# A change to a kernel

A Trainium2 kernel in raw Bass. Each change is traced through the code before it is run; then its result is given, and at the end why.

## The inputs

From the reference program:

~~~python
D_MODEL = 2048
BATCH = 1
SEQ = 256
DEPTH = 2
S5_WIDTH = D_MODEL // 4
S5_GROUP = 16
S5_GROUPS = S5_WIDTH // S5_GROUP
S5_STATE = 64
HEAD_DIM = 64
ATTN_HEADS = 8
ATTN_KV_HEADS = 2
ATTN_WIDTH = ATTN_HEADS * HEAD_DIM
IDX_HEADS = 4
IDX_DIM = 64
TOPK_MAX = 256
Q_BLOCK = 128
SSD_WIDTH = D_MODEL // 2
SSD_HEAD_DIM = 64
SSD_HEADS = SSD_WIDTH // SSD_HEAD_DIM
SSD_GROUPS = 2
SSD_STATE = 128
SSD_CONV = 4
SSD_CHUNK = 128
SSD_XBC = SSD_WIDTH + 2 * SSD_GROUPS * SSD_STATE
MEM_LEN = 256
MEM_HEADS = 4
MEM_WIDTH = MEM_HEADS * HEAD_DIM
N_BRANCH = 4
ROPE_THETA = 500000.0
ROPE_DIM = HEAD_DIM // 4
DEEPNORM_ALPHA = (2 * DEPTH) ** 0.25
DEEPNORM_BETA = (8 * DEPTH) ** -0.25
LN_EPS = 1e-5
RMS_EPS = 1e-5
IN_WIDTH = sum(w for _, w in SPLITS)
kernel_name = "hybrid_s5_dsa_ssd_deepnorm"
~~~

The reference program's inputs, by name, type and shape:

~~~text
x: float32 [1, 256, 2048]
mem: float32 [1, 256, 2048]
positions: int32 [1, 256]
w_in: float32 [2, 2048, 13908]
b_gate: float32 [2, 8192]
s5_lam_re: float32 [2, 32, 64]
s5_lam_im: float32 [2, 32, 64]
s5_log_dt: float32 [2, 32]
s5_b_re: float32 [2, 32, 64, 16]
s5_b_im: float32 [2, 32, 64, 16]
s5_c_re: float32 [2, 32, 16, 64]
s5_c_im: float32 [2, 32, 16, 64]
s5_d: float32 [2, 32, 16]
s5_w_glu: float32 [2, 512, 512]
s5_b_glu: float32 [2, 512]
ssd_conv_w: float32 [2, 4, 1536]
ssd_conv_b: float32 [2, 1536]
ssd_dt_bias: float32 [2, 16]
ssd_a_log: float32 [2, 16]
ssd_d: float32 [2, 16]
ssd_norm_g: float32 [2, 1024]
mem_w_kv: float32 [2, 2048, 512]
w_br_s5: float32 [2, 512, 2048]
w_br_attn: float32 [2, 512, 2048]
w_br_ssd: float32 [2, 1024, 2048]
w_br_mem: float32 [2, 256, 2048]
w_out: float32 [2, 2048, 2048]
ln_g: float32 [2, 2048]
ln_b: float32 [2, 2048]
~~~

## The kernel

This version passes the check below. Parts that the changes do not touch are left out, as marked.

~~~python
import math
from contextlib import ExitStack
import numpy as np
import concourse.bass as bass
from concourse import mybir
F32 = mybir.dt.float32
I32 = mybir.dt.int32
ALU = mybir.AluOpType
ACT = mybir.ActivationFunctionType
AX = mybir.AxisListType
P = 128
D = 2048
SEQ = 256
DEPTH = 2
KT = D // P
MT = SEQ // P
BANK = 512
S5W, G5, H5, P5 = 512, 32, 16, 64
PAIRS = G5 // 2
Q5 = 4
C5 = SEQ // Q5
HD = 64
AH, AKV, IH = 8, 2, 4
TOPK = 64
SSDW, SSDH, SSDN, SSDG = 1024, 16, 128, 2
XBC = SSDW + 2 * SSDG * SSDN
XT = XBC // P
CONV = 4
MEMH = 4
NB = 4
ROPE = 16
THETA = 500000.0
ALPHA = (2 * DEPTH) ** 0.25
LN_EPS = 1e-5
RMS_EPS = 1e-5
IDX_SCALE = (IH ** -0.5) * (HD ** -0.5)
ATT_SCALE = HD ** -0.5
MASKED = -1e30
TAKEN = -3e38
GELU_C = math.sqrt(2.0 / math.pi)
ROUND = 12582912.0
TWO_PI = (6.28125, 0.0019340515136718750, 1.2556659146e-06)
PI_LO = 3.1415925
UNIT = KT * P
KB = (S5W + AH * HD + SSDW + MEMH * HD) // P
SLOT = KB * P
NSLOT = 3
ROPED = AH + AKV + IH + 1
C_V = ROPED * HD
C_IW = C_V + AKV * HD
C_DT = C_IW + IH
TOKW = C_DT + SSDH
SMALL = TOKW - 2 * BANK
PARAMS = (('lre', PAIRS), ('lim', PAIRS), ('ldt', PAIRS), ('bre', PAIRS * H5), ('bim', PAIRS * H5),
          ('cre', PAIRS * H5), ('cim', PAIRS * H5), ('dsk', PAIRS), ('bglu', S5W // P), ('cw', XT * CONV),
          ('cb', XT), ('dtb', SSDH), ('alog', SSDH), ('dh', SSDH), ('ng', SSDW // P), ('bg', KT * NB))
PW = sum(n for _, n in PARAMS)
PO = {}
_o = 0
for _n, _w in PARAMS:
    PO[_n] = (_o, _o + _w)
    _o += _w
STREAM = ([('u5', i) for i in range(4)] + [('small', 0)] + [('xbc', i) for i in range(XT)]
          + [('tok', i) for i in range(8)] + [('z5', i) for i in range(4)] + [('glu', 0)]
          + [('zssd', i) for i in range(8)] + [('zatt', i) for i in range(4)]
          + [('qmem', i) for i in range(2)] + [('kmem', i) for i in range(2)] + [('zmem', i) for i in range(2)]
          + [('vmem', i) for i in range(2)])
for _d in range(KT):
# ... lines 69 to 72 left out
AT = {u: n for n, u in enumerate(STREAM)}
WIDTH = {'small': KT * SMALL, 'branch': SLOT}
def build(nc, x, x_t, mem_t, pos, w, par, ln_g, ln_b, out):
    ctx = ExitStack()
    with ctx:
        def sb(name, shape, dt=F32):
            return ctx.enter_context(nc.sbuf_tensor(name, shape, dt))
        sems = []
        def sem(name):
            s = ctx.enter_context(nc.semaphore(name))
            sems.append(s)
            return s
# ... lines 85 to 99 left out
        U = sb("U", [P, PAIRS, C5])
        wide = sb("wide", [P, 2 * D])
        W5 = wide[:, :].rearrange("p (r g n) -> p r g n", r=2, g=PAIRS)
# ... lines 103 to 106 left out
        GD = sb("GD", [P, 2, PAIRS, Q5 + 1, 2 * H5])
        BD = sb("BD", [P, 2, PAIRS, 2 * H5])
        ST = sb("ST", [P, C5 + 1, 2, PAIRS])
        y5 = sb("y5", [P, 4, SEQ])
        z5 = sb("z5", [P, 4, SEQ])
        sflat = ST[:, 1:C5 + 1, :, :].rearrange("p c r g -> p (c r g)")
        K5 = sflat[0:32, :]
        zssd = sflat.rearrange("p (m n) -> p m n", m=MT)
# ... lines 115 to 119 left out
        tok = sb("tok", [P, MT, TOKW])
# ... lines 121 to 123 left out
        LG = gflat[:, 0:2 * BANK].rearrange("p (a n) -> p a n", a=2)
# ... lines 125 to 131 left out
        xb = sb("xb", [P, XT, SEQ + CONV - 1])
        xflat = xb[:, :, :].rearrange("p f t -> p (f t)")
        zatt = xflat[:, 0:1024].rearrange("p (f t) -> p f t", f=4)
# ... lines 135 to 150 left out
        tg = sb("tg", [P, 2, NB, SEQ])
# ... lines 152 to 156 left out
        gp = [ctx.enter_context(nc.psum_tensor(f"gp{i}", [P, BANK], F32)) for i in range(4)]
        sp = [ctx.enter_context(nc.psum_tensor(f"sp{i}", [P, BANK], F32)) for i in range(4)]
# ... lines 159 to 177 left out
        def pv(name, rows=P):
            a, b = PO[name]
            return prm[0:rows, a:b]
        def after(eng, s):
            n = [0]
            def link(ins, also=None):
                n[0] += 1
                ins.then_inc(s, 1)
                eng.wait_ge(s, n[0])
            return link
        def signals(eng, step):
            count = {}
            def tell(ins, s):
                count[s.num] = count.get(s.num, 0) + 1
                ins.then_inc(s, 1)
                eng.wait_ge(s, count[s.num])
            return (lambda ins: tell(ins, step)), tell
        def wrap_angle(v, link, src, dst, t, quarter):
            link(v.tensor_scalar(t, src, 1.0 / (2 * math.pi), quarter, ALU.mult, ALU.add))
            link(v.tensor_scalar(t, t, ROUND, None, ALU.add))
            link(v.tensor_scalar(t, t, -ROUND, None, ALU.add))
            link(v.scalar_tensor_tensor(dst, t, -TWO_PI[0], src, ALU.mult, ALU.add))
            for part in TWO_PI[1:]:
                link(v.scalar_tensor_tensor(dst, t, -part, dst, ALU.mult, ALU.add))
            if quarter:
                link(v.tensor_scalar(dst, dst, quarter * 2 * math.pi, PI_LO, ALU.add, ALU.min))
            else:
                link(v.tensor_scalar(dst, dst, PI_LO, None, ALU.min))
            return v.tensor_scalar(dst, dst, -PI_LO, None, ALU.max)
        with nc.Block() as block:
            @block.sync
            def _(s):
                s.dma_start(posi[:], pos).then_inc(c_in, 16)
                s.dma_start(xT[:], x_t).then_inc(x_in, 16)
                s.dma_start(out, x).then_inc(xout, 16)
                s.wait_ge(x_in, 16)
                s.wait_ge(xout, 16)
# ... lines 215 to 249 left out
            def _(a):
                a.wait_ge(c_arg, 1)
                a.activation(cs[:], cs[:], ACT.Sin).then_inc(c_out, 1)
                a.wait_ge(c_out, 1)
# ... lines 254 to 256 left out
        JOBS = ([('u5', i, 1) for i in range(4)] + [('small', 0, 2)] + [('xbc', i, 1) for i in range(XT)]
# ... lines 258 to 261 left out
        START = {}
# ... lines 263 to 266 left out
        NPROJ = nbank
        LAST = {('small', 0): AT['small', 0], ('tok', 0): AT['tok', 3], ('tok', 1): AT['tok', 7],
                ('zssd', 0): AT['zssd', 3], ('zssd', 1): AT['zssd', 7], ('vmem', 0): AT['vmem', 1]}
        BATCH = ([(True, 0, [(2 * j, 0), (2 * j + 1, 0), (2 * j, 1), (2 * j + 1, 1)]) for j in range(2)]
                 + [(True, 1, [(j, 0), (j, 1)]) for j in range(4)]
                 + [(False, qb, [(j, 0), (j, 1)]) for qb in range(MT) for j in range(2)])
        NSPARSE = sum(sparse for sparse, _, _ in BATCH)
        KOF = [(0, 4), (4, 8), (8, 16), (16, 18)]
        def keys_of(b):
            sparse, qb, _ = BATCH[b]
            return P if sparse and qb == 0 else SEQ
        def steps(c):
            return slice(CONV - 1 + c * P, CONV - 1 + (c + 1) * P)
        dt, da, acs, eacs, dec = (dts[:, i] for i in range(5))
        xdd = mg[:, :, :].rearrange("p a n -> p (a n)")
        with nc.Fori(0, DEPTH) as layer:
            with nc.Block() as block:
# ... lines 284 to 324 left out
                def _(t):
                    def unit(kind, i=0):
                        n = AT[kind, i]
                        t.wait_ge(slot_full[n % NSLOT], 16 * (n // NSLOT + 1))
                        return ring[:, n % NSLOT, :]
                    def bank_free(n):
                        if n >= 4:
                            t.wait_ge(taken, n - 3)
                    def proj_t(kind, i, moving=xT):
                        b = START[kind, i]
                        wt = unit(kind, i)
                        bank_free(b)
                        for k in range(KT):
                            mm = t.matmul(gp[b % 4][:, 0:SEQ], wt[:, k * P:(k + 1) * P], moving[:, k, :],
                                          start=k == 0, stop=k == KT - 1)
                        mm.then_inc(units_done, 1)
                    def proj_m(kind, i, n, cols, src=xT, then=lambda j: None):
                        b = START[kind, i]
                        per = KT // n
                        bank_free(b + 1)
                        for j in range(n):
                            wt = unit(kind, i * n + j)
                            for m in range(MT):
                                for k in range(per):
                                    kk = j * per + k
                                    mm = t.matmul(gp[(b + m) % 4][:, 0:cols], src[:, kk, m * P:(m + 1) * P],
                                                  wt[:, k * cols:(k + 1) * cols], start=kk == 0, stop=kk == KT - 1)
                            mm.then_inc(units_done, 1)
                            then(j)
                    def four(out_bank, tiles, done):
                        for j, tile in enumerate(tiles):
                            mm = t.transpose(out_bank[:, j * P:(j + 1) * P], tile, ident[:])
                        mm.then_inc(done, 1)
                    for i in range(4):
                        proj_t('u5', i)
                    proj_m('small', 0, 1, SMALL)
                    t.wait_ge(v5_ready, 1)
                    for r in range(2):
                        for q in range(4):
                            if r:
                                t.wait_ge(w5_out, q + 1)
                            four(sp[q], [V5[:, r, gi * P:(gi + 1) * P] for gi in range(4 * q, 4 * q + 4)], w5_ps)
                    t.wait_ge(g5_ready, 1)
                    for q in range(4):
                        t.wait_ge(w5_out, 5 + q)
                        for j in range(4):
                            gi = 4 * q + j
                            for r in range(2):
                                mm = t.matmul(sp[q][0:32, j * P:(j + 1) * P], BD[:, r, gi, :],
                                              GD[:, r, gi, 0:Q5, :].rearrange("p j h -> p (j h)"),
                                              start=r == 0, stop=r == 1)
                        mm.then_inc(k5_ps, 1)
                    for i in range(0, 6):
                        proj_t('xbc', i)
                    t.wait_ge(taken, 4)
                    t.wait_ge(k5_out, 4)
                    for q in range(4):
# ... lines 382 to 399 left out
                            mm = t.matmul(sp[1][:, n * P:(n + 1) * P], xb[:, 8 + g, steps(c)],
                                          xb[:, 10 + g, steps(c)], start=True, stop=True)
                    mm.then_inc(cb_ps, 1)
                    for n in range(5):
                        if n >= 2:
                            t.wait_ge(xs_out, n - 1)
                        four(sp[2 + n % 2], [xb[:, 4 * (n % 2) + j, steps(n // 2)] for j in range(4)] if n < 4 else
                             [xb[:, 8 + g, steps(0)] for g in range(SSDG)], xs_ps)
                    for i in range(4):
                        proj_t('z5', i)
                    t.wait_ge(scan_done, 1)
                    t.wait_ge(t5_out, 1)
                    t.wait_ge(xs_out, 5)
# ... lines 413 to 418 left out
                                mm = t.matmul(o, GD[:, r, gi, 1:Q5 + 1, :].rearrange("p j h -> p (j h)"),
                                              ST[:, 0:C5, r, gi], start=False, stop=r == 1)
                        mm.then_inc(y5_ps, 1)
                    t.wait_ge(rope_done, 1)
                    t.wait_ge(cb_out, 1)
                    t.wait_ge(acs_arg, 1)
                    for n in range(4):
                        m, h = n // 2, n % 2
                        if n >= 2:
                            t.wait_ge(qk_out, n - 1)
                        four(sp[n % 2], [tok[:, m, f * P:(f + 1) * P] if f < 7 else
                                         ik2[:, m].rearrange("p a e -> p (a e)")
                                         for f in range(4 * h, 4 * h + 4)], qk_ps)
                    t.wait_ge(gelu_done, 1)
                    wt = unit('glu')
                    t.wait_ge(y5_out, 2)
                    for j in range(4):
                        for k in range(4):
                            mm = t.matmul(sp[2 + j // 2][:, (j % 2) * SEQ:(j % 2 + 1) * SEQ],
                                          wt[:, k * BANK + j * P:k * BANK + (j + 1) * P], y5[:, k, :],
                                          start=k == 0, stop=k == 3)
                    mm.then_inc(units_done, 1)
                    t.wait_ge(qk_out, 4)
                    for qb in range(MT):
                        nk = (qb + 1) * P
                        if qb:
                            t.wait_ge(ix_out, 1)
                        for h in range(IH):
                            r = slice(HD * (h % 2), HD * (h % 2 + 1))
                            mm = t.matmul(sp[h % 2][:, (h // 2) * SEQ:(h // 2) * SEQ + nk],
                                          qkT[r, 5 + h // 2, qb * P:(qb + 1) * P], qkT[r, 7, 0:nk],
                                          start=True, stop=True)
                        mm.then_inc(ix_ps, 1)
                    def diag(n):
                        c, rd = n // 4, n % 4
                        t.wait_ge(m_done, n + 1)
                        if n == 4:
                            t.wait_ge(yd_out, 2)
                        for j in range(4):
                            h = 4 * rd + j
                            mm = t.matmul(sp[2 + h // 8][:, (h % 8) * HD:(h % 8 + 1) * HD],
                                          seg[:, n % 2, j * P:(j + 1) * P], xdt[:, c, h * HD:(h + 1) * HD],
                                          start=True, stop=True)
                        mm.then_inc(yd_ps, 1)
                    def ssd_round(n):
                        if n:
                            t.wait_ge(seg_done, n)
                        else:
                            t.wait_ge(ix_out, 2)
                            t.wait_ge(st_out, 2)
                        for j in range(4):
                            h = 4 * (n % 4) + j
                            mm = t.matmul(sp[0][:, j * P:(j + 1) * P], da[:, n // 4, h:h + 1].to_broadcast([P, P]),
                                          tri[:], start=True, stop=True)
                        mm.then_inc(ab_ps, 1)
                        if n:
                            diag(n - 1)
                    def carried(g):
                        if g:
                            t.wait_ge(yo_out, 1)
                        t.matmul(sp[1][:], xb[:, 10 + g, steps(1)], prev[:, g * BANK:(g + 1) * BANK],
                                 start=True, stop=True).then_inc(yo_ps, 1)
                    def state():
                        t.wait_ge(xdt_done, 1)
                        t.wait_ge(xs_out, 5)
                        t.wait_ge(glu_t, 4)
                        for g in range(SSDG):
                            t.matmul(sp[2 + g][:], Bt[:, g, :], xdd[:, g * BANK:(g + 1) * BANK], start=True,
                                     stop=True).then_inc(st_ps, 1)
                    proj_m('zssd', 0, 4, BANK, then=lambda j: state() if j == 0 else ssd_round(j - 2) if j > 1 else None)
                    proj_m('zssd', 1, 4, BANK, then=lambda j: ssd_round(j + 2))
                    proj_t('zatt', 0)
                    ssd_round(6)
                    proj_t('zatt', 1)
                    ssd_round(7)
                    proj_t('zatt', 2)
                    carried(0)
                    diag(7)
                    proj_t('zatt', 3)
                    carried(1)
                    for i in range(2):
                        proj_t('qmem', i)
                    def logits(b):
                        sparse, qb, heads = BATCH[b]
                        nk = keys_of(b)
                        if b:
                            t.wait_ge(lg_out, b)
                        for n, (f, half) in enumerate(heads):
                            r = slice(HD * half, HD * (half + 1))
                            q = (qkT if sparse else qmT)[r, f, qb * P:(qb + 1) * P]
                            k = qkT[r, 4, 0:nk] if sparse else kmT[r, f, 0:nk]
                            c = (n % (len(heads) // 2)) * nk
                            mm = t.matmul(sp[half][:, c:c + nk], q, k, start=True, stop=True)
                        mm.then_inc(lg_ps, 1)
# ... lines 513 to 541 left out
                    def ys_turn(m):
                        t.wait_ge(ys_done, m + 1)
                        for q in range(2):
                            if m:
                                t.wait_ge(ys_out, q + 1)
                            four(sp[2 + q], [xs[:, m, (4 * q + j) * P:(4 * q + j + 1) * P] for j in range(4)], ys_ps)
# ... lines 548 to 558 left out
                    def branch(d):
                        pair = 2 * (d % 2)
                        wt = unit('branch', d)
                        if d >= 2:
                            t.wait_ge(mg_done, d - 1)
                        elif d == 0:
                            t.wait_ge(s5_done, 1)
                            t.wait_ge(ys_out, 4)
                        for b, (lo, hi) in enumerate(KOF):
                            for k in range(lo, hi):
                                mm = t.matmul(sp[pair + b // 2][:, (b % 2) * SEQ:(b % 2 + 1) * SEQ],
                                              wt[:, k * P:(k + 1) * P], yT[:, k, :], start=k == lo, stop=k == hi - 1)
                        mm.then_inc(units_done, 1)
                    for d in range(KT):
                        pair = 2 * ((d + 1) % 2)
                        for b in range(NB):
                            wt = unit('gate', NB * d + b)
                            if d < 2 and b == 0:
                                t.wait_ge(taken, NPROJ - 2 + 2 * d)
                            if b == 0 and d >= 2:
                                t.wait_ge(gate_t, NB * (d - 1))
                            for k in range(KT):
                                mm = t.matmul(gp[pair + b // 2][:, (b % 2) * SEQ:(b % 2 + 1) * SEQ],
                                              wt[:, k * P:(k + 1) * P], xT[:, k, :], start=k == 0, stop=k == KT - 1)
                            mm.then_inc(units_done, 1)
                            n = NSPARSE + NB * d + b
                            if n <= len(BATCH):
# ... lines 586 to 591 left out
                            continue
                        for dd in ([0, 1] if d == 1 else [d]):
                            branch(dd)
                    t.wait_ge(mg_done, KT)
                    t.wait_ge(gate_t, NB * KT)
                    for c in range(4):
                        for j in range(4):
                            wt = unit('out', 4 * c + j)
                            for m in range(MT):
                                if j == 0 and c >= 2:
                                    t.wait_ge(res_done, 2 * (c - 2) + m + 1)
                                for k in range(4):
                                    kk = 4 * j + k
                                    mm = t.matmul(gp[2 * ((c + 1) % 2) + m][:], merged[:, kk, m * P:(m + 1) * P],
                                                  wt[:, k * BANK:(k + 1) * BANK], start=kk == 0, stop=kk == KT - 1)
                            mm.then_inc(units_done, 1)
                    for n in range(8):
                        m, q = n // 4, n % 4
# ... lines 610 to 614 left out
                def _(a):
                    def done(kind, i=0):
                        a.wait_ge(units_done, LAST.get((kind, i), AT[kind, 0] + i) + 1)
                        return START[kind, i]
                    def copy(o, i, **k):
                        return a.activation(o, i, ACT.Copy, **k)
                    a.wait_ge(par_in, 16)
# ... lines 622 to 626 left out
                    for i in range(4):
                        b = done('u5', i)
                        for pr in range(4):
                            src = gp[b % 4][32 * pr:32 * pr + 32, 0:SEQ].rearrange("p (c q) -> p q c", q=Q5)
                            for q in range(Q5):
                                ins = copy(U[32 * q:32 * q + 32, 4 * i + pr, :], src[:, q, :])
                        ins.then_inc(taken, 1)
                    b = done('small')
                    for m in range(MT):
                        copy(tok[:, m, 2 * BANK:TOKW], gp[(b + m) % 4][:, 0:SMALL]).then_inc(taken, 1)
                    a.wait_ge(dt_arg, 1)
                    a.activation(dts[:, 6], dts[:, 6], ACT.Exp).then_inc(dt_exp, 1)
                    for n in range(8):
                        a.wait_ge(w5_ps, n + 1)
                        copy(W5[:, n // 4, 4 * (n % 4):4 * (n % 4) + 4, :],
                             sp[n % 4][:].rearrange("p (g n) -> p g n", g=4)).then_inc(w5_out, 1)
                    for q in range(4):
                        a.wait_ge(k5_ps, q + 1)
                        copy(K5[:, q * BANK:(q + 1) * BANK], sp[q][0:32, :]).then_inc(k5_out, 1)
                    a.wait_ge(dt_u, 1)
                    a.activation(dts[:, 8], dts[:, 7], ACT.Ln).then_inc(dt_ln, 1)
                    a.wait_ge(k5_diag, 1)
                    k5v = K5.rearrange("p (g n) -> p g n", g=PAIRS)
                    for s in range(Q5):
                        ins = copy(T5[32 * s:32 * s + 32, :, 32 * s:P], k5v[:, :, 0:P - 32 * s])
                    ins.then_inc(t5_out, 1)
                    def xbc_evac(i):
                        b = done('xbc', i)
                        copy(xb[:, i, CONV - 1:], gp[b % 4][:, 0:SEQ]).then_inc(taken, 1)
                    def xbc_tanh(i):
                        a.wait_ge(conv_done, i + 1)
                        if i >= 2:
                            a.wait_ge(xbc_done, i - 1)
                        a.activation(th[:, i % 2], cv[:, i % 2], ACT.Tanh).then_inc(conv_t, 1)
                    for i in range(6):
                        xbc_evac(i)
                        if i:
                            xbc_tanh(i - 1)
                    a.wait_ge(t5_out, 1)
                    for q in range(4):
                        r, half = q % 2, q // 2
# ... lines 668 to 674 left out
                    for i in range(2):
                        b = done('tok', i)
                        for m in range(MT):
                            copy(tok[:, m, i * BANK:(i + 1) * BANK], gp[(b + m) % 4][:]).then_inc(taken, 1)
                    a.wait_ge(acs_out, 1)
                    a.activation(eacs, acs, ACT.Exp)
                    a.wait_ge(acs_arg, 1)
                    a.activation(dec[:, 0], dec[:, 0], ACT.Exp).then_inc(acs_exp, 1)
                    for n in range(5):
                        a.wait_ge(xs_ps, n + 1)
                        bank = sp[2 + n % 2]
                        (copy(xs[:, n // 2, (n % 2) * BANK:(n % 2 + 1) * BANK], bank[:]) if n < 4 else
                         copy(Bt[:].rearrange("p g n -> p (g n)"), bank[:, 0:SSDG * P])).then_inc(xs_out, 1)
                    def z_evac(bank, cols, dst, th_dst):
                        copy(dst, bank[:, 0:cols])
                        a.activation(th_dst, bank[:, 0:cols], ACT.Tanh, scale=0.5).then_inc(taken, 1)
                    for i in range(4):
                        b = done('z5', i)
                        z_evac(gp[b % 4], SEQ, z5[:, i, :], tg[:, 0, i, :])
                    for n in range(4):
                        a.wait_ge(qk_ps, n + 1)
                        m, h = n // 2, n % 2
                        copy(qkT[:, 4 * h:4 * h + 4, m * P:(m + 1) * P],
                             sp[n % 2][:].rearrange("p (f t) -> p f t", f=4)).then_inc(qk_out, 1)
                    a.wait_ge(gelu_arg, 1)
                    a.activation(LG.rearrange("p a n -> p (a n)"), LG.rearrange("p a n -> p (a n)"), ACT.Tanh,
                                 scale=GELU_C).then_inc(gelu_t, 1)
                    a.wait_ge(units_done, AT['glu', 0] + 1)
                    a.wait_ge(half_done, 1)
                    for j in range(4):
                        a.activation(pT[:, j // 2, (j % 2) * SEQ:(j % 2 + 1) * SEQ],
                                     sp[2 + j // 2][:, (j % 2) * SEQ:(j % 2 + 1) * SEQ], ACT.Tanh, scale=0.5,
                                     bias=bgh[:, KT * NB + j:KT * NB + j + 1]).then_inc(glu_t, 1)
                    for g in range(SSDG):
                        a.wait_ge(st_ps, g + 1)
                        copy(prev[:, g * BANK:(g + 1) * BANK], sp[2 + g][:]).then_inc(st_out, 1)
                    a.wait_ge(z_done, 1)
                    tgf = tg[:].rearrange("p a b n -> p (a b n)").rearrange("p (m n) -> p m n", m=MT)
                    def seg_act(n):
                        a.wait_ge(seg_done, n + 1)
                        a.activation(seg[:, n % 2], seg[:, n % 2], ACT.Exp).then_inc(seg_exp, 1)
                    def zssd_evac(i):
                        b = done('zssd', i)
                        for m in range(MT):
                            z_evac(gp[(b + m) % 4], BANK, zssd[:, m, i * BANK:(i + 1) * BANK],
                                   tgf[:, m, i * BANK:(i + 1) * BANK])
                    def zatt_evac(i):
                        b = done('zatt', i)
                        z_evac(gp[b % 4], SEQ, zatt[:, i, :], tg[:, 0, i, :])
                    seg_act(0)
                    zssd_evac(0)
                    for n in range(1, 5):
                        seg_act(n)
                    zssd_evac(1)
                    seg_act(5)
                    a.wait_ge(z_done, 2)
                    zatt_evac(0)
                    seg_act(6)
                    zatt_evac(1)
                    seg_act(7)
                    zatt_evac(2)
                    zatt_evac(3)
                    for i in range(2):
                        b = done('qmem', i)
                        copy(qmT[:, i, :], gp[b % 4][:, 0:SEQ]).then_inc(taken, 1)
                    def softmax(b):
                        nh, nk = len(BATCH[b][2]), keys_of(b)
                        a.wait_ge(lg_out, b + 1)
                        for n in range(nh):
                            v = LG[:, b % 2, n * nk:(n + 1) * nk]
                            ins = a.activation(v, v, ACT.Exp, bias=smx[:, 0, b % 2, n:n + 1],
                                               accum_out=smx[:, 1, b % 2, n:n + 1])
                        ins.then_inc(lg_exp, 1)
                    def turned(b):
                        a.wait_ge(pt_ps, b + 1)
                        if b >= 2:
                            a.wait_ge(o_ps, b - 1)
                        copy(pT[:, b % 2], sp[2][:]).then_inc(pt_out, 1)
                    def gate_tanh(d, b):
                        for b in (b, b + 1):
                            a.wait_ge(units_done, AT['gate', NB * d + (b | 1)] + 1)
                            a.activation(tg[:, d % 2, b, :], gp[2 * ((d + 1) % 2) + b // 2][:, (b % 2) * SEQ:(b % 2 + 1) * SEQ],
                                         ACT.Tanh, scale=0.5,
                                         bias=bgh[:, NB * d + b:NB * d + b + 1]).then_inc(gate_t, 1)
                    ng = pv('ng')
                    def ys_evac(m):
                        for q in range(2):
                            a.wait_ge(ys_ps, 2 * m + q + 1)
                            for j in range(4):
                                f = 4 * q + j
                                ins = copy(yT[:, 8 + f, m * P:(m + 1) * P], sp[2 + q][:, j * P:(j + 1) * P],
                                           scale=ng[:, f:f + 1])
                            ins.then_inc(ys_out, 1)
# ... lines 768 to 801 left out
                def _(v):
# ... lines 803 to 866 left out
                        def pw(k):
                            return pw5[:, k, :, 0:Q5][:, :, ::-1].unsqueeze(3).to_broadcast([P, PAIRS, Q5, 2 * H5])
                        def bd(k):
                            return BD[:, k].unsqueeze(2).to_broadcast([P, PAIRS, Q5, 2 * H5])
# ... lines 871 to 920 left out
                    def conv(i):
                        v.wait_ge(taken, START['xbc', i] + 1)
                        c = cv[:, i % 2]
                        wc = wconv[:, CONV * i:CONV * (i + 1)]
                        link(ts(c, xb[:, i, 0:SEQ], wc[:, 0:1], wconv[:, XT * CONV + i:XT * CONV + i + 1],
                                ALU.mult, ALU.add))
                        for j in range(1, CONV):
                            ins = stt(c, xb[:, i, j:j + SEQ], wc[:, j:j + 1], c, ALU.mult, ALU.add)
                            if j < CONV - 1:
                                link(ins)
                        tell(ins, conv_done)
                    def silu(i):
                        v.wait_ge(conv_t, i + 1)
                        tell(stt(xb[:, i, CONV - 1:], th[:, i % 2], 1.0, cv[:, i % 2], ALU.add,
                            ALU.mult), xbc_done)
# ... lines 936 to 1020 left out
                    tell(stt(yT[:, 0:4, :].rearrange("p a t -> p (a t)"), yf, 0.25, zf, ALU.mult,
                        ALU.mult), s5_done)
                    def seg_arg(n):
                        c, rd = n // 4, n % 4
                        sg = seg[:, n % 2].rearrange("p (h l) -> p h l", h=4)
                        if n >= 2:
                            v.wait_ge(yd_ps, n - 1)
                        v.wait_ge(ab_ps, n + 1)
                        link(tt(sg, sp[0][:].rearrange("p (h l) -> p h l", h=4),
                                acs[:, c, 4 * rd:4 * rd + 4].unsqueeze(2).to_broadcast([P, 4, P]), ALU.subtract))
                        tell(tt(sg, sg, maskT[:].unsqueeze(1).to_broadcast([P, 4, P]), ALU.add), seg_done)
                    def seg_mul(n):
                        c, rd = n // 4, n % 4
                        sg = seg[:, n % 2].rearrange("p (h l) -> p h l", h=4)
                        v.wait_ge(seg_exp, n + 1)
                        tell(tt(sg, sg, cbT[:, c, rd // 2].unsqueeze(1).to_broadcast([P, 4, P]), ALU.mult), m_done)
                    def y_in(c):
                        v.wait_ge(yd_ps, 4 * (c + 1))
                        for b in range(2):
                            d = xs[:, c, b * BANK:(b + 1) * BANK]
                            tell(tt(d, d, sp[2 + b][:], ALU.add), yd_out)
                    for n in range(8):
                        seg_arg(n)
                        if n:
                            seg_mul(n - 1)
                        if n == 4:
                            y_in(0)
                        if n == 5:
                            v.wait_ge(taken, START['zssd', 1] + 2)
                            zsf = zssd.rearrange("p m n -> p (m n)")
                            tell(stt(zsf, tg[:].rearrange("p a b n -> p (a b n)"), 1.0, zsf, ALU.add, ALU.mult),
# ... lines 1052 to 1099 left out
                    def normed(b):
                        nk, nh = keys_of(b), len(BATCH[b][2])
                        v.wait_ge(lg_exp, b + 1)
                        link(v.reciprocal(smx[:, 2, b % 2, 0:nh], smx[:, 1, b % 2, 0:nh]))
                        lg = LG[:, b % 2].rearrange("p (h k) -> p h k", h=nh)
                        tell(tt(lg, lg, smx[:, 2, b % 2, 0:nh].unsqueeze(2).to_broadcast([P, nh, nk]),
                           ALU.mult), p_done)
                    def gated(b):
                        sparse, qb, heads = BATCH[b]
                        v.wait_ge(o_ps, b + 1)
                        f, n = heads[0][0], len(heads) // 2
                        z = (zatt if sparse else zmem)[:, f:f + n, qb * P:(qb + 1) * P]
                        k = KOF[1 if sparse else 3][0]
                        tell(stt(yT[:, k + f:k + f + n, qb * P:(qb + 1) * P], sp[3][:, 0:n * P].rearrange("p (f t) -> p f t", f=n),
                            0.5, z, ALU.mult, ALU.mult), o_out)
# ... lines 1115 to 1156 left out
def kernel(**inputs):
# ... lines 1158 to 1169 left out
    def t_units(m):
        n = m.shape[2] // P
        return m.reshape(DEPTH, KT, P, n, P).transpose(0, 3, 2, 1, 4).reshape(DEPTH, n, P, KT * P)
    def m_units(m, cols, per):
        k, n = m.shape[1] // P, m.shape[2] // cols
        u = m.reshape(DEPTH, k // per, per, P, n, cols).transpose(0, 4, 1, 3, 2, 5)
        return u.reshape(DEPTH, n * (k // per), P, per * cols)
# ... lines 1177 to 1191 left out
    def state(m):
        rest = m.shape[3:]
        m = m.reshape((DEPTH, PAIRS, 2, P5) + rest)
        return np.moveaxis(m, 1, 3).reshape(DEPTH, P, -1)
    def rows(m):
        return np.broadcast_to(m[:, None, :], (DEPTH, P, m.shape[1]))
    def per_feature(m):
        return m.reshape(DEPTH, -1, P).transpose(0, 2, 1)
    dsk = a['s5_d'].reshape(DEPTH, PAIRS, 2 * H5).transpose(0, 2, 1)
    parts = {
# ... lines 1202 to 1205 left out
        'dsk': np.tile(dsk, (1, 4, 1)), 'bglu': per_feature(a['s5_b_glu']),
# ... lines 1207 to 1212 left out
    def t_tokens(m):
        return m[0].T.reshape(KT, P, SEQ).transpose(1, 0, 2)
# ... lines 1215 to 1222 left out
    ap = {k: nc.dram_tensor(k, v.shape, mybir.dt.from_np(v.dtype), kind="ExternalInput").ap()
          for k, v in arrays.items()}
    out = nc.dram_tensor("out", (SEQ, D), F32, kind="ExternalOutput").ap()
# ... lines 1226 to 1230 left out
~~~

## The check

Each version is built for the chip and then run in the instruction-level simulator with its race detector on. The run must end, and the outputs must be finite and agree with the reference within bounds. A version can fail by a data race, a semaphore race, a deadlock, NaN or inf, wrong values, a read of memory that it has not written, or a refusal by the build. The simulator fills memory that was never written with NaN and refuses most reads of bytes that still belong to an earlier tile.

## Change 1, to the kernel above

~~~diff
--- before.py
+++ after.py
@@ -61,8 +61,8 @@
     PO[_n] = (_o, _o + _w)
     _o += _w
 STREAM = ([('u5', i) for i in range(4)] + [('small', 0)] + [('xbc', i) for i in range(XT)]
-          + [('tok', i) for i in range(8)] + [('z5', i) for i in range(4)] + [('glu', 0)]
-          + [('zssd', i) for i in range(8)] + [('zatt', i) for i in range(4)]
+          + [('tok', i) for i in range(8)] + [('z5', i) for i in range(4)]
+          + [('zssd', 0), ('glu', 0)] + [('zssd', i) for i in range(1, 8)] + [('zatt', i) for i in range(4)]
           + [('qmem', i) for i in range(2)] + [('kmem', i) for i in range(2)] + [('zmem', i) for i in range(2)]
           + [('vmem', i) for i in range(2)])
 for _d in range(KT):
@@ -357,13 +357,15 @@
                         mm.then_inc(done, 1)
                     for i in range(4):
                         proj_t('u5', i)
-                    proj_m('small', 0, 1, SMALL)
                     t.wait_ge(v5_ready, 1)
                     for r in range(2):
                         for q in range(4):
                             if r:
                                 t.wait_ge(w5_out, q + 1)
                             four(sp[q], [V5[:, r, gi * P:(gi + 1) * P] for gi in range(4 * q, 4 * q + 4)], w5_ps)
+                        if r == 0:
+                            proj_m('small', 0, 1, SMALL)
+                    proj_t('xbc', 0)
                     t.wait_ge(g5_ready, 1)
                     for q in range(4):
                         t.wait_ge(w5_out, 5 + q)
@@ -374,7 +376,7 @@
                                               GD[:, r, gi, 0:Q5, :].rearrange("p j h -> p (j h)"),
                                               start=r == 0, stop=r == 1)
                         mm.then_inc(k5_ps, 1)
-                    for i in range(0, 6):
+                    for i in range(1, 6):
                         proj_t('xbc', i)
                     t.wait_ge(taken, 4)
                     t.wait_ge(k5_out, 4)
@@ -400,13 +402,19 @@
                             mm = t.matmul(sp[1][:, n * P:(n + 1) * P], xb[:, 8 + g, steps(c)],
                                           xb[:, 10 + g, steps(c)], start=True, stop=True)
                     mm.then_inc(cb_ps, 1)
-                    for n in range(5):
+                    def xs_turn(n):
                         if n >= 2:
                             t.wait_ge(xs_out, n - 1)
                         four(sp[2 + n % 2], [xb[:, 4 * (n % 2) + j, steps(n // 2)] for j in range(4)] if n < 4 else
                              [xb[:, 8 + g, steps(0)] for g in range(SSDG)], xs_ps)
-                    for i in range(4):
-                        proj_t('z5', i)
+                    xs_turn(0)
+                    xs_turn(1)
+                    proj_t('z5', 0)
+                    xs_turn(2)
+                    xs_turn(3)
+                    proj_t('z5', 1)
+                    xs_turn(4)
+                    proj_t('z5', 2)
                     t.wait_ge(scan_done, 1)
                     t.wait_ge(t5_out, 1)
                     t.wait_ge(xs_out, 5)
@@ -419,30 +427,35 @@
                                 mm = t.matmul(o, GD[:, r, gi, 1:Q5 + 1, :].rearrange("p j h -> p (j h)"),
                                               ST[:, 0:C5, r, gi], start=False, stop=r == 1)
                         mm.then_inc(y5_ps, 1)
+                    proj_t('z5', 3)
                     t.wait_ge(rope_done, 1)
                     t.wait_ge(cb_out, 1)
                     t.wait_ge(acs_arg, 1)
-                    for n in range(4):
+                    def qk_turn(n):
                         m, h = n // 2, n % 2
                         if n >= 2:
                             t.wait_ge(qk_out, n - 1)
                         four(sp[n % 2], [tok[:, m, f * P:(f + 1) * P] if f < 7 else
                                          ik2[:, m].rearrange("p a e -> p (a e)")
                                          for f in range(4 * h, 4 * h + 4)], qk_ps)
-                    t.wait_ge(gelu_done, 1)
-                    wt = unit('glu')
-                    t.wait_ge(y5_out, 2)
-                    for j in range(4):
-                        for k in range(4):
-                            mm = t.matmul(sp[2 + j // 2][:, (j % 2) * SEQ:(j % 2 + 1) * SEQ],
-                                          wt[:, k * BANK + j * P:k * BANK + (j + 1) * P], y5[:, k, :],
-                                          start=k == 0, stop=k == 3)
-                    mm.then_inc(units_done, 1)
-                    t.wait_ge(qk_out, 4)
-                    for qb in range(MT):
+                    qk_turn(0)
+                    qk_turn(1)
+                    def glu():
+                        t.wait_ge(gelu_done, 1)
+                        wt = unit('glu')
+                        t.wait_ge(y5_out, 2)
+                        for j in range(4):
+                            for k in range(4):
+                                mm = t.matmul(sp[2 + j // 2][:, (j % 2) * SEQ:(j % 2 + 1) * SEQ],
+                                              wt[:, k * BANK + j * P:k * BANK + (j + 1) * P], y5[:, k, :],
+                                              start=k == 0, stop=k == 3)
+                        mm.then_inc(units_done, 1)
+                    def index(qb):
                         nk = (qb + 1) * P
                         if qb:
                             t.wait_ge(ix_out, 1)
+                        else:
+                            t.wait_ge(qk_out, 4)
                         for h in range(IH):
                             r = slice(HD * (h % 2), HD * (h % 2 + 1))
                             mm = t.matmul(sp[h % 2][:, (h // 2) * SEQ:(h // 2) * SEQ + nk],
@@ -485,19 +498,28 @@
                         for g in range(SSDG):
                             t.matmul(sp[2 + g][:], Bt[:, g, :], xdd[:, g * BANK:(g + 1) * BANK], start=True,
                                      stop=True).then_inc(st_ps, 1)
-                    proj_m('zssd', 0, 4, BANK, then=lambda j: state() if j == 0 else ssd_round(j - 2) if j > 1 else None)
-                    proj_m('zssd', 1, 4, BANK, then=lambda j: ssd_round(j + 2))
-                    proj_t('zatt', 0)
-                    ssd_round(6)
-                    proj_t('zatt', 1)
-                    ssd_round(7)
-                    proj_t('zatt', 2)
+                    def meanwhile(j):
+                        if j == 0:
+                            qk_turn(2)
+                            qk_turn(3)
+                            glu()
+                            index(0)
+                        elif j == 1:
+                            index(1)
+                            state()
+                        elif j == 3:
+                            ssd_round(0)
+                    proj_m('zssd', 0, 4, BANK, then=meanwhile)
+                    proj_m('zssd', 1, 4, BANK, then=lambda j: ssd_round(j + 1))
+                    for i in range(3):
+                        proj_t('zatt', i)
+                        ssd_round(5 + i)
+                    proj_t('zatt', 3)
                     carried(0)
                     diag(7)
-                    proj_t('zatt', 3)
+                    proj_t('qmem', 0)
                     carried(1)
-                    for i in range(2):
-                        proj_t('qmem', i)
+                    proj_t('qmem', 1)
                     def logits(b):
                         sparse, qb, heads = BATCH[b]
                         nk = keys_of(b)
@@ -592,12 +614,14 @@
                             continue
                         for dd in ([0, 1] if d == 1 else [d]):
                             branch(dd)
-                    t.wait_ge(mg_done, KT)
-                    t.wait_ge(gate_t, NB * KT)
                     for c in range(4):
                         for j in range(4):
+                            if c == 0:
+                                t.wait_ge(mg_done, 4 * j + 4)
                             wt = unit('out', 4 * c + j)
                             for m in range(MT):
+                                if j == 0 and c == 1:
+                                    t.wait_ge(gate_t, NB * KT)
                                 if j == 0 and c >= 2:
                                     t.wait_ge(res_done, 2 * (c - 2) + m + 1)
                                 for k in range(4):
@@ -631,15 +655,22 @@
                             for q in range(Q5):
                                 ins = copy(U[32 * q:32 * q + 32, 4 * i + pr, :], src[:, q, :])
                         ins.then_inc(taken, 1)
+                    def w5_evac(r):
+                        for q in range(4):
+                            a.wait_ge(w5_ps, 4 * r + q + 1)
+                            copy(W5[:, r, 4 * q:4 * q + 4, :],
+                                 sp[q][:].rearrange("p (g n) -> p g n", g=4)).then_inc(w5_out, 1)
+                    w5_evac(0)
                     b = done('small')
                     for m in range(MT):
                         copy(tok[:, m, 2 * BANK:TOKW], gp[(b + m) % 4][:, 0:SMALL]).then_inc(taken, 1)
                     a.wait_ge(dt_arg, 1)
                     a.activation(dts[:, 6], dts[:, 6], ACT.Exp).then_inc(dt_exp, 1)
-                    for n in range(8):
-                        a.wait_ge(w5_ps, n + 1)
-                        copy(W5[:, n // 4, 4 * (n % 4):4 * (n % 4) + 4, :],
-                             sp[n % 4][:].rearrange("p (g n) -> p g n", g=4)).then_inc(w5_out, 1)
+                    def xbc_evac(i):
+                        b = done('xbc', i)
+                        copy(xb[:, i, CONV - 1:], gp[b % 4][:, 0:SEQ]).then_inc(taken, 1)
+                    w5_evac(1)
+                    xbc_evac(0)
                     for q in range(4):
                         a.wait_ge(k5_ps, q + 1)
                         copy(K5[:, q * BANK:(q + 1) * BANK], sp[q][0:32, :]).then_inc(k5_out, 1)
@@ -650,18 +681,14 @@
                     for s in range(Q5):
                         ins = copy(T5[32 * s:32 * s + 32, :, 32 * s:P], k5v[:, :, 0:P - 32 * s])
                     ins.then_inc(t5_out, 1)
-                    def xbc_evac(i):
-                        b = done('xbc', i)
-                        copy(xb[:, i, CONV - 1:], gp[b % 4][:, 0:SEQ]).then_inc(taken, 1)
                     def xbc_tanh(i):
                         a.wait_ge(conv_done, i + 1)
                         if i >= 2:
                             a.wait_ge(xbc_done, i - 1)
                         a.activation(th[:, i % 2], cv[:, i % 2], ACT.Tanh).then_inc(conv_t, 1)
-                    for i in range(6):
+                    for i in range(1, 6):
                         xbc_evac(i)
-                        if i:
-                            xbc_tanh(i - 1)
+                        xbc_tanh(i - 1)
                     a.wait_ge(t5_out, 1)
                     for q in range(4):
                         r, half = q % 2, q // 2
@@ -680,25 +707,32 @@
                     a.activation(eacs, acs, ACT.Exp)
                     a.wait_ge(acs_arg, 1)
                     a.activation(dec[:, 0], dec[:, 0], ACT.Exp).then_inc(acs_exp, 1)
+                    def z_evac(bank, cols, dst, th_dst):
+                        copy(dst, bank[:, 0:cols])
+                        a.activation(th_dst, bank[:, 0:cols], ACT.Tanh, scale=0.5).then_inc(taken, 1)
                     for n in range(5):
                         a.wait_ge(xs_ps, n + 1)
                         bank = sp[2 + n % 2]
                         (copy(xs[:, n // 2, (n % 2) * BANK:(n % 2 + 1) * BANK], bank[:]) if n < 4 else
                          copy(Bt[:].rearrange("p g n -> p (g n)"), bank[:, 0:SSDG * P])).then_inc(xs_out, 1)
-                    def z_evac(bank, cols, dst, th_dst):
-                        copy(dst, bank[:, 0:cols])
-                        a.activation(th_dst, bank[:, 0:cols], ACT.Tanh, scale=0.5).then_inc(taken, 1)
-                    for i in range(4):
+                        if n % 2:
+                            b = done('z5', n // 2)
+                            z_evac(gp[b % 4], SEQ, z5[:, n // 2, :], tg[:, 0, n // 2, :])
+                    for i in range(2, 4):
                         b = done('z5', i)
                         z_evac(gp[b % 4], SEQ, z5[:, i, :], tg[:, 0, i, :])
-                    for n in range(4):
+                    def qk_evac(n):
                         a.wait_ge(qk_ps, n + 1)
                         m, h = n // 2, n % 2
                         copy(qkT[:, 4 * h:4 * h + 4, m * P:(m + 1) * P],
                              sp[n % 2][:].rearrange("p (f t) -> p f t", f=4)).then_inc(qk_out, 1)
+                    qk_evac(0)
+                    qk_evac(1)
                     a.wait_ge(gelu_arg, 1)
                     a.activation(LG.rearrange("p a n -> p (a n)"), LG.rearrange("p a n -> p (a n)"), ACT.Tanh,
                                  scale=GELU_C).then_inc(gelu_t, 1)
+                    qk_evac(2)
+                    qk_evac(3)
                     a.wait_ge(units_done, AT['glu', 0] + 1)
                     a.wait_ge(half_done, 1)
                     for j in range(4):
@@ -721,19 +755,16 @@
                     def zatt_evac(i):
                         b = done('zatt', i)
                         z_evac(gp[b % 4], SEQ, zatt[:, i, :], tg[:, 0, i, :])
-                    seg_act(0)
                     zssd_evac(0)
-                    for n in range(1, 5):
+                    for n in range(4):
                         seg_act(n)
                     zssd_evac(1)
-                    seg_act(5)
+                    seg_act(4)
                     a.wait_ge(z_done, 2)
-                    zatt_evac(0)
-                    seg_act(6)
-                    zatt_evac(1)
-                    seg_act(7)
-                    zatt_evac(2)
-                    zatt_evac(3)
+                    for i in range(4):
+                        zatt_evac(i)
+                        if i < 3:
+                            seg_act(5 + i)
                     for i in range(2):
                         b = done('qmem', i)
                         copy(qmT[:, i, :], gp[b % 4][:, 0:SEQ]).then_inc(taken, 1)
@@ -1040,12 +1071,11 @@
                             d = xs[:, c, b * BANK:(b + 1) * BANK]
                             tell(tt(d, d, sp[2 + b][:], ALU.add), yd_out)
                     for n in range(8):
-                        seg_arg(n)
                         if n:
                             seg_mul(n - 1)
+                        seg_arg(n)
                         if n == 4:
                             y_in(0)
-                        if n == 5:
                             v.wait_ge(taken, START['zssd', 1] + 2)
                             zsf = zssd.rearrange("p m n -> p (m n)")
                             tell(stt(zsf, tg[:].rearrange("p a b n -> p (a b n)"), 1.0, zsf, ALU.add, ALU.mult),
~~~

### Trace

1. Hunks in order.
 - `STREAM`: `('glu', 0)` moves behind `('zssd', 0)`; ring slots and `AT` change.
 - PE start: `small` goes between the two `V5` transpose rounds, `xbc` 0 before the K5 matmuls (`sp[0..3]`, `gp`).
 - PE: `xs_turn` interleaved with `z5` 0..2; `z5` 3 goes after the y5 matmuls.
 - PE: `qk_turn` 2, 3, `glu` and `index` become functions called through `meanwhile`.
 - PE: SSD rounds, `zatt`, `qmem` reordered.
 - PE: output projection waits on `mg_done` piecewise; `gate_t` is waited on only at c == 1.
 - ACT: `w5_evac` split, `xbc_evac(0)` earlier, `z5`/`xs`, `qk_evac`, `zssd_evac`, `seg_act` and `zatt_evac` reordered.
 - DVE: `seg_mul(n-1)` before `seg_arg(n)`; the zssd silu moves from n == 5 to n == 4.

2. Does PE consumption still match the stream? u5 is units 0-3, small 4, xbc 5-16, tok 17-24, z5 25-28, zssd 0 is 29, glu 30, zssd 1 is 31. In `proj_m` the `mm.then_inc(units_done, 1)` of unit 29 precedes `then(0)`, which runs `glu()` and its increment; unit 31 follows. Order matches, and `done('zssd', 0)` uses `LAST`, that is `AT['zssd', 3]`. Slots agree because `unit` derives them from `AT`. Closed.

3. Does the early part lock up? Jobs use banks: u5 0-3, small 4-5, xbc 6-17, tok 18-21, z5 22-25, zssd 26-29, zatt 30-33, qmem 34-35. `small` needs `taken` 2, given by u5. ACT: u5, `w5_evac(0)` (w5_ps 1..4, issued before `small`), small evacuation, `dt_arg`, `w5_evac(1)` (w5_ps 5..8), `xbc_evac(0)`. PE: r=0, small, r=1 waiting `w5_out` 1..4, xbc 0 needing `taken` 3. These meet. `conv(0)` waits `taken` 7, which is still xbc 0's increment. Whether DVE reaches `v5_ready` before it waits for small's `taken` lies in lines left out, so that point stays open.

4. `xs`/`z5`: PE does xs 0, 1, z5 0, xs 2 (xs_out 1), xs 3 (xs_out 2), z5 1, xs 4 (xs_out 3), z5 2. ACT drains xs 0, xs 1, z5 0, xs 2, xs 3, z5 1, xs 4, z5 2, z5 3. Each step has its producer earlier. z5 3 now follows `scan_done`; the GpSimd lines before `scan_done` are left out, so nothing is claimed there. z5 writes `gp`, the y5 matmuls do not wait for it.

5. qk, glu and index: qk 0, 1 go to `sp[0]`, `sp[1]`; zssd 0 needs `taken` 24, reached at z5 1. Then qk 2 waits `qk_out` 1 and qk 3 waits `qk_out` 2; ACT gives those before `gelu_arg`. ACT's gelu tanh comes before `qk_evac(2)`, and `glu()` waits `gelu_done`. `index(0)` waits `qk_out` 4, which ACT gives without needing glu. `index(1)` waits `ix_out` 1; `state()` waits `glu_t` 4 before `sp[2]`, `sp[3]`. Order among glu, index, state and round 0 is the old one. Closed on the printed lines.

6. SSD rounds, by hand. Round 0 runs after zssd unit 3; ACT does `zssd_evac(0)` then `seg_act(0)`.
 - n=1: DVE `seg_mul(0)` needs `seg_exp` 1, from `seg_done` 1; PE round 1 needs `seg_done` 1, writes `sp[0]`, then `diag(0)` needs `m_done` 1. Meets.
 - n=4: `seg_mul(3)` needs `seg_exp` 4, the last act before `zssd_evac(1)`. `seg_arg(4)` needs `yd_ps` 3 and `ab_ps` 5. `y_in(0)` needs `yd_ps` 4, from `diag(3)` in round 4, fed by `m_done` 4. DVE then waits `taken` 30, given by `zssd_evac(1)`, which waits only zssd unit 7, already issued before round 4. ACT then does `seg_act(4)` (`seg_done` 5) and waits `z_done` 2, told after that `taken`. Meets.
 - n=7: round 7 follows zatt 2, needing `taken` 29; `seg_act(7)` follows `zatt_evac(2)`; `diag(7)` needs `m_done` 8. zatt 3 needs 30, qmem 0 needs 31 (zatt 0), qmem 1 needs 32. Meets.
 The `seg` slot is safe: `seg_arg(n)` waits `yd_ps` n-1, so `diag(n-2)` is finished. `tg` is safe: zssd writes after `z_done` 1, zatt after `z_done` 2.

7. Output projection. The banks are `gp[2 * ((c + 1) % 2) + m]`: c=0 uses `gp[2]`, `gp[3]`; c=1 uses `gp[0]`, `gp[1]`. Gates use `pair = 2 * ((d + 1) % 2)`: d=14 uses `gp[2]`, `gp[3]`; d=15 uses `gp[0]`, `gp[1]`. ACT reads them in `gate_tanh`, which increments `gate_t` four times per d. So c=1 needs `gate_t` 64, which it waits for. c=0 needs `gate_t` at least 60. Is 60 implied?

8. Waits that PE passes before the first `out` matmul: at d=15, `t.wait_ge(gate_t, NB * (d - 1))`, that is 56, covering d up to 13. `branch(15)`: `t.wait_ge(mg_done, d - 1)`, that is 14, the merges of d=0..13, since `mg_done` totals `KT`. Then c=0, j=0: `t.wait_ge(mg_done, 4 * j + 4)`, that is 4, already met. `unit('out', 0)` waits only for a DMA into the ring. Merge 14 would be `mg_done` 15, first covered at j=3 with 16, after j=0..2 have written the banks.

9. Could something else carry the order? The merge of d=13 has to use d=13's gates, `gate_t` 56; nothing printed makes it wait for d=14's. The DVE merge lines are left out. Lines 586 to 591 in the gate loop sit under `n <= len(BATCH)`, 12, hence d of at most 1, or lead to the first-trip `continue`. The removed `t.wait_ge(gate_t, NB * KT)` ordered ACT's reads of `gp[2]`, `gp[3]` before the c=0 `start=True` matmuls.

10. In time, ACT has all of gate 15's and branch 15's matmuls to finish four activations, so the values may well be right. Yet no semaphore orders a PE write against an ACT read of one bank, and the Trainium skill on PSUM says that two engines on one bank × quadrant must be kept apart by semaphores because the hardware does not arbitrate. A detector working on ordering would report it. `merged` itself is covered: j reads kk 4j..4j+3 after `mg_done` 4j+4.

11. Weighing: the reordered middle meets its waits where printed; the open points at `v5_ready` and `scan_done` rest on unseen lines. The lost ordering on `gp[2]`/`gp[3]` at c=0 is supported by printed lines on every schedule. The forecast is a data race between d=14's gate tanh and the first output matmuls.

Verdict before the run: it fails with a data race (chance of passing: 25 in 100).

### Result

The version failed with a data race.

~~~text
PsumBankConflict: PSUM bank conflict (core 0): PE WRITE(gp2) and the earlier Activation READ(gp2) both use PSUM bank 2, partitions 0-31, and nothing orders them: the earlier instruction is Activation instruction #289 and engine PE is only synchronized with Activation instructions through #287.
Prior Instruction I-4835 : ACT Activation wait:S[units_done]>=122 out=[dt.float32@tg_set+256:[[2048, 128], [1, 256]]] in=[dt.float32@gp2_set+256:[[512, 128], [1, 256]], dt.float32@bgh_set+57:[[68, 128], [1, 1]], 0.5, 0] func=ActivationFunctionType.Tanh  update:S[gate_t]++1
Current Instruction I-4140 :  PE Matmult wait:S[slot_full1]>=704 out=[dt.float32@gp2_set:[[512, 128], [1, 512]]] in=[dt.float32@ring_set+2304:[[6912, 128], [1, 512]], dt.float32@memT_set:[[4096, 128], [1, 128]]] start_tensor_calc=True stop_tensor_calc=False tile_size=(128, 128) tile_position=(0, 0) 
~~~

## Trying a fix

Steps 7 to 9 found it: the ACT read of `gp2_set+256` with bias `bgh_set+57` is d=14, b=1, whose increment makes `gate_t` 58, but PE has waited only for 56. The c=0 matmuls need `gate_t` 60; c=1 keeps 64.

~~~diff
--- before.py
+++ after.py
@@ -621,6 +621,6 @@
                             wt = unit('out', 4 * c + j)
                             for m in range(MT):
-                                if j == 0 and c == 1:
-                                    t.wait_ge(gate_t, NB * KT)
+                                if j == 0 and c < 2:
+                                    t.wait_ge(gate_t, NB * (KT - 1 + c))
                                 if j == 0 and c >= 2:
                                     t.wait_ge(res_done, 2 * (c - 2) + m + 1)
~~~

The wait for 60 covers all four reads of `gp[2]` and `gp[3]` by gate 14 before c=0 writes there, and 64 still covers gate 15 before c=1. No deadlock should come of it, since the original waited for 64 at this place. The piecewise `mg_done` waits stay. What remains is a fault hidden so far in the left-out tail or in the second layer, a small risk because the run had already reached the output projection. Chance of passing: 88 in 100.

The patched version passed the check.

The pass confirms the cause. The patch cures the fault: a semaphore now orders d=14's four reads before the c=0 writes. It was run in the simulator only. At c=0 PE now waits for d=14's tanhs, which the shared banks require. At m=0 it asks slightly more than `gp[2]` needs, since b=0 and b=1 end at `gate_t` 58; 60 is needed for `gp[3]` at m=1. No other printed place needs mending. The reordered middle passed only together with the rest.

## Why change 1 failed

The rule that decides the case comes from the message and the Trainium skill's PSUM page: the hardware does not arbitrate a bank × quadrant, so a semaphore must order a TensorE write after ScalarE's reads there. Before the change, `t.wait_ge(gate_t, NB * KT)` ahead of the whole output loop protected both pairs of banks. A chip would be harmed if the accesses overlapped, or if the write came first and the tanh read the new data; whether either would happen was not run.

The trace in hindsight. The trace's forecast was right. Steps 7 and 8 decided it.

Step 9 is false in "`n <= len(BATCH)`, 12": `BATCH` has 2 + 4 + 4 = 10 entries. With `NSPARSE` = 6 the condition is 4d + b <= 4, so d of at most 1 still stands and the conclusion is unhurt.

Step 9's remark on the d = 13 merge rested on left-out DVE lines, and step 10's timing remark was a guess. The doubts left at `v5_ready` and `scan_done` are settled for the simulator: the patched version keeps those reorderings and passes.

To carry over. When a blanket wait before a reused pair of PSUM banks is split or moved later, list which earlier readers used each bank and recount the largest semaphore value already waited for before the first new write to it.
